# A change to a kernel

A Trainium2 kernel in Tile. Each change is traced through the code before it is run; then its result is given, and at the end why.

## The inputs

From the reference program:

~~~python
D_MODEL = 1024
BATCH = 1
SEQ = 1024
DEPTH = 1
HEAD_DIM = 64
HEADS_PER_GROUP = 4
DILATED_GROUPS = ((128, 1), (512, 4), (2048, 16))
N_ATTN_GROUPS = len(DILATED_GROUPS)
N_ATTN_HEADS = N_ATTN_GROUPS * HEADS_PER_GROUP
ATTN_WIDTH = N_ATTN_HEADS * HEAD_DIM
ATTN_OUT_WIDTH = HEADS_PER_GROUP * HEAD_DIM
BLOCK = 128
N_BUCKETS = 32
MAX_DISTANCE = 2048
NEG_INF = -1e30
SSM_GROUP = 16
SSM_WIDTH = 512
SSM_GROUPS = SSM_WIDTH // SSM_GROUP
SSM_STATE = 64
DT_MIN = 1e-3
DT_MAX = 1e-1
D_FF = 2816
EPS = 1e-6
IN_WIDTH = 3 * ATTN_WIDTH + SSM_WIDTH + 2 * D_MODEL
kernel_name = "hybrid_dilated_attn_s5_macaron"
~~~

The reference program's inputs, by name, type and shape:

~~~text
x: float32 [1, 1024, 1024]
ffn1_norm: float32 [1, 1024]
ffn1_w_gate: float32 [1, 1024, 2816]
ffn1_w_up: float32 [1, 1024, 2816]
ffn1_w_down: float32 [1, 2816, 1024]
mix_norm: float32 [1, 1024]
w_in: float32 [1, 1024, 4864]
gate_bias: float32 [1, 2048]
rel_bias_table: float32 [32, 12]
ssm_a_re: float32 [1, 32, 64]
ssm_a_im: float32 [1, 32, 64]
ssm_log_dt: float32 [1, 32]
ssm_b_re: float32 [1, 32, 64, 16]
ssm_b_im: float32 [1, 32, 64, 16]
ssm_c_re: float32 [1, 32, 16, 64]
ssm_c_im: float32 [1, 32, 16, 64]
ssm_d: float32 [1, 512]
ssm_w_glu: float32 [1, 512, 1024]
w_attn_branch: float32 [1, 256, 1024]
w_ssm_branch: float32 [1, 512, 1024]
w_out: float32 [1, 1024, 1024]
ffn2_norm: float32 [1, 1024]
ffn2_w_gate: float32 [1, 1024, 2816]
ffn2_w_up: float32 [1, 1024, 2816]
ffn2_w_down: float32 [1, 2816, 1024]
final_norm: float32 [1024]
~~~

## The kernel

This version passes the check below. Parts that the changes do not touch are left out, as marked.

~~~python
import math
from contextlib import ExitStack
import numpy as np
import concourse.bass as bass
import concourse.tile as tile
from concourse import mybir
from concourse._compat import with_exitstack
F32 = mybir.dt.float32
F32R = mybir.dt.float32r
I32 = mybir.dt.int32
AF = mybir.ActivationFunctionType
OP = mybir.AluOpType
AX = mybir.AxisListType
S = 1024
D = 1024
KD = 8
NT = 8
FF = 2816
NF = FF // 128
EPS = 1e-6
# ... lines 21 to 39 left out
def tile_layer(ctx: ExitStack, tc: tile.TileContext, w, out: bass.AP, taps=None):
    nc = tc.nc
    ctx.enter_context(tc.manual_schedule())
    consts = ctx.enter_context(tc.tile_pool(name="consts", bufs=1))
# ... lines 44 to 46 left out
    V, A, G, P = nc.vector, nc.scalar, nc.gpsimd, nc.tensor
    def bank(i):
        return ps.tile([128, 512], F32, name=f"bank{i}", tag=f"bank{i}")
    def slot(name, dt=F32):
        return sb.tile([128, 1024], dt, name=name, tag="g", bufs=41)
    def half_slot(name):
        return sb.tile([128, 512], F32, name=name, tag="h", bufs=15)
    def two(name):
        t = slot(name)
        return t[:, :512], t[:, 512:]
    def dt_(shape, name):
        return dram.tile(list(shape), F32, name=name)
    def split(hi, lo, src, scale=None, e=None):
        if scale is None:
            A.copy(out=hi, in_=src)
            (e or V).tensor_tensor(out=lo, in0=src, in1=hi.bitcast(F32), op=OP.subtract)
        else:
            A.activation(out=hi, in_=src, func=AF.Copy, scale=scale)
            V.scalar_tensor_tensor(lo, src, scale, hi.bitcast(F32), op0=OP.mult, op1=OP.subtract)
    pid = half_slot("pid")[:, :128]
    G.iota(pid, pattern=[[1, 128]], base=0, channel_multiplier=-1, allow_small_or_imprecise_dtypes=True)
    ident = consts.tile([128, 128], F32, name="ident")
    V.tensor_scalar(ident, pid, 0.0, None, op0=OP.is_equal)
    gains = consts.tile([128, 3, KD], F32, name="gains")
# ... lines 71 to 74 left out
    def load_to(n):
        while st["load"] < min(n, len(loads)):
            raws[st["load"]] = loads[st["load"]]()
            st["load"] += 1
    def pump(to):
        to = min(to, len(makes))
        while st["make"] < to:
            while st["pre"] < min(st["make"] + st["pre_ahead"], len(makes)):
                need, pre = makes[st["pre"]][:2]
                load_to(need)
                if pre:
                    pre()
                st["pre"] += 1
            units[st["make"]] = makes[st["make"]][2]()
            st["make"] += 1
            nx = makes[min(st["make"], len(makes) - 1)]
            load_to(nx[0] + min(st["rb"], nx[3]))
    def next_unit(ahead=None):
        n = st["use"]
        st["use"] += 1
        pump(n + 1 + (st["ahead"] if ahead is None else ahead))
        return units.pop(n)
    def pair(name):
        t = slot(name, F32R)
        return t[:, :512], t[:, 512:]
    def plain(dma):
        i = len(loads)
        def load():
            r = slot("wraw")
            dma(r)
            return r
        def make():
            hi, lo = slot("whi", F32R), slot("wlo", F32R)
            split(hi, lo, raws.pop(i), None, G)
            return hi, lo
        loads.append(load)
        makes.append((i + 1, None, make, 9))
    def small(src):
# ... lines 113 to 117 left out
        def make():
            p = pair("ap")
            split(p[0], p[1], raws.pop(i))
# ... lines 121 to 123 left out
    def cols(ap, c0, n=128):
        k = ap.shape[0] // 128
        src = ap.rearrange("(k p) c -> p k c", p=128)[:, :, c0:c0 + n]
        plain(lambda r: nc.sync.dma_start(out=r.rearrange("p (k c) -> p k c", k=k), in_=src))
    def mm3(pt, lhs, rhs, start, stop, more=False):
        P.matmul(pt, lhsT=lhs[0], rhs=rhs[0], start=start, stop=False, skip_group_check=more)
        P.matmul(pt, lhsT=lhs[0], rhs=rhs[1], start=False, stop=False, skip_group_check=more)
        P.matmul(pt, lhsT=lhs[1], rhs=rhs[0], start=False, stop=stop, skip_group_check=more)
    HALF = (slice(0, 512), slice(512, 1024))
    def proj(pt, u, rhs, off=0, step=128, k0=0, k1=None):
        n = len(rhs)
        for k in range(k0, n if k1 is None else k1):
            kk = slice(off + step * k, off + step * k + 128)
            mm3(pt, (u[0][:, kk], u[1][:, kk]), rhs[k], k == 0, k == n - 1)
# ... lines 138 to 144 stand in the diff
        if dve:
            V.tensor_tensor_reduce(o, x, x, 1.0, 0.0, OP.mult, OP.add, acc)
# ... lines 147 to 156 stand in the diff
            E.tensor_scalar(m, r, r, z, op0=OP.mult, op1=OP.mult)
            E.tensor_scalar(r, m, 1.5, r, op0=OP.add, op1=OP.mult)
    pend = []
    def settle(left=0):
        while len(pend) > left:
            pend.pop(0)()
    def norm_to(t):
        h, i = divmod(t, 4)
        V.tensor_scalar(XN[t], X[t], SS[h][:, 1, i:i + 1], None, op0=OP.mult)
    def rstd_first(h, i0, i1, E):
        y, r, m, _, z = (SS[h][:, i, i0:i1] for i in range(5))
        E.tensor_scalar(y, y, 1.0 / D, EPS, op0=OP.mult, op1=OP.add)
        E.tensor_scalar(z, y, -0.5, None, op0=OP.mult)
        E.tensor_scalar(r.bitcast(I32), y.bitcast(I32), -0.5, float(0x5F3759DF), op0=OP.mult, op1=OP.add)
        for _ in range(3):
            E.tensor_tensor(out=m, in0=r, in1=r, op=OP.mult)
            E.tensor_tensor(out=m, in0=m, in1=z, op=OP.mult)
            if E is V:
                E.scalar_tensor_tensor(r, m, 1.5, r, op0=OP.add, op1=OP.mult)
            else:
                E.tensor_scalar(m, m, 1.5, None, op0=OP.add)
                E.tensor_tensor(out=r, in0=m, in1=r, op=OP.mult)
    def norm_act(t):
        h, i = divmod(t, 4)
        A.activation(out=XN[t], in_=X[t], func=AF.Copy, scale=SS[h][:, 1, i:i + 1])
    def turned(h, k, b):
        pt = bank(b)
        for i in range(4):
# ... lines 185 to 256 stand in the diff
    def seven(ap, c0):
        c = {}
        def load(d2):
            def f():
                r = slot("wraw").rearrange("p (k c) -> p k c", k=4)
                src = ap[512 * d2:512 * d2 + 512, c0:c0 + 256].rearrange("(k p) c -> p k c", p=128)
                nc.sync.dma_start(out=r, in_=src)
                c[f"a1{d2 + 1}"], c[f"a2{d2 + 1}"] = r[:, :, :128], r[:, :, 128:]
                return None
            return f
        def comb(name, a, b, op, into=None):
            def f():
                o = c[into] if into else half_slot(name).rearrange("p (k c) -> p k c", k=4)
                V.tensor_tensor(out=o, in0=c[a], in1=c[b], op=op)
                c[name] = o
            return f
        pre = {"S2": (comb("S1", "a21", "a22", OP.add), comb("S2", "S1", "a11", OP.subtract)),
               "S3": (comb("S3", "a21", "a11", OP.subtract, "a21"),),
               "S4": (comb("S4", "a12", "S2", OP.subtract, "S2"),)}
        def make(name):
            def f():
                p = pair("wp")
                pv = [x.rearrange("p (k c) -> p k c", k=4) for x in p]
                split(pv[0], pv[1], c[name])
                if name == "S1":
                    del c["S1"]
                return p
# ... lines 284 to 286 left out
    def seven_units(ms):
# ... lines 288 to 290 left out
        for x, n in enumerate(FIRST):
            makes.extend((i + (j + 1 if x == 0 else len(us) + j + 1),) + m[2][n] + (min(x, 1) * 0,)
                         for j, m in enumerate(us))
        i = len(loads)
        for j, m in enumerate(us):
# ... lines 296 to 300 left out
    aD = dt_((NF // 2, 7, 128, 512), "aD")
    def ffn_units(i):
        g, u, d = (w[f"ffn{i}_w_{n}"][0] for n in ("gate", "up", "down"))
        ms = [seven(x, 256 * c) for c in range(NF // 2) for x in (g, u)]
        seven_units(ms)
        down_units(d, NF // 2, lambda n, c: small(aD[c, n]))
    MID = "in the middle of a product"
    def product(pt, a, b, new):
        for k in range(4):
            kk = slice(128 * k, 128 * k + 128)
            mm3(pt, (a[0][:, kk], a[1][:, kk]), b[k], new and k == 0, k == 3, not new)
            if k == 1:
                yield MID
# ... lines 314 to 316 left out
        def add(self, o, t, then=None):
# ... lines 318 to 327 left out
            while self:
                self.step()
    def sevens(H, second_half, n, banks, head_banks, spare, emit, each, scale=lambda m: None, freed=None):
        head = {}
        def keep(m, pt):
            s1 = half_slot("s1")
            if scale(m) is None:
                A.copy(out=s1, in_=pt)
            else:
                A.activation(out=s1, in_=pt, func=AF.Copy, scale=scale(m))
            return s1
        def plus(m, o, pt, t):
            if scale(m) is None:
# ... lines 341 to 355 stand in the diff
                next(second_half)
# ... lines 357 to 363 stand in the diff
        def used(m, name):
            if freed is not None and m == n - 1:
                del H[name]
                freed.append(name)
        def matrix(m):
            b0, b1, b2 = banks(m)
            if m in head:
                pa, s1 = head.pop(m)
                emit(m, (0, 0), pa, None)
            else:
                pa = bank(b0)
                yield from product(pa, next_unit(), H["b11"], True)
                used(m, "b11")
                s1 = keep(m, pa)
                yield
                px = bank(b1)
                yield from product(px, next_unit(), H["T2"], True)
                used(m, "T2")
                plus(m, s1, px, s1)
                yield
                yield from product(pa, next_unit(), H["b21"], False)
                used(m, "b21")
                emit(m, (0, 0), pa, None)
                yield
            py = bank(b2)
            yield from product(py, next_unit(), H["T1"], True)
            used(m, "T1")
# ... lines 391 to 393 left out
            pz = bank(b1)
            yield from product(pz, next_unit(), H["T3"], True)
            used(m, "T3")
            emit(m, (1, 1), pz, s2)
            yield
            yield from product(py, next_unit(), H["b22"], False)
            used(m, "b22")
            emit(m, (0, 1), py, s1)
            yield
            yield from product(pz, next_unit(), H["T4"], False)
            used(m, "T4")
            emit(m, (1, 0), pz, s1)
            yield
# ... lines 407 to 414 stand in the diff
        SG, late, AB, slow = {}, Stores(), {}, []
        def emit(m, blk, pt, sbf):
            c, up = divmod(m, 2)
            if not up:
                t = half_slot("sg")
                if sbf is None:
                    A.activation(out=t, in_=pt, func=AF.Silu)
                else:
                    V.tensor_tensor(out=t, in0=pt, in1=sbf, op=OP.add)
                    A.activation(out=t, in_=t, func=AF.Silu)
                SG[blk] = t
            else:
                t = SG.pop(blk)
# ... lines 428 to 434 left out
                if blk == (1, 0):
                    combine_left(c, dict(AB))
                    AB.clear()
        def combine_left(c, ab):
            def tt(o, a, b, op):
                def f():
                    if o == "S1":
                        ab["S1"], ab["S2"] = two("S12")
                    elif o not in ab:
                        ab[o] = half_slot(o)
                    G.tensor_tensor(out=ab[o], in0=ab[a], in1=ab[b], op=op)
                    store(o)
                return f
            def store(*names):
                late.extend((aD[c, LEFT.index(n)], ab[n]) for n in names)
            store((0, 0), (1, 0), (1, 1))
            slow.extend((tt("S1", (0, 1), (1, 1), OP.add), tt("S2", "S1", (0, 0), OP.subtract),
                         tt((0, 1), (0, 0), (0, 1), OP.subtract), tt("S4", (1, 0), "S2", OP.subtract)))
        def each():
# ... lines 454 to 460 stand in the diff
    LEFT = ((0, 0), (1, 0), "S2", "S1", "S4", (0, 1), (1, 1))
    def down_units(d, n, left):
        ev, od, t1 = {}, {}, {}
        def load(x, c, r):
            def f():
                x[c] = slot("wraw")
                nc.sync.dma_start(out=x[c], in_=d[128 * r:128 * r + 128, :])
            return f
        def tt(o, a, b, op):
            return lambda: G.tensor_tensor(out=o(), in0=a(), in1=b(), op=op)
        def t1_(c):
            def f():
                t1[c] = half_slot("T1")
                G.tensor_tensor(out=t1[c], in0=od[c][:, HALF[1]], in1=ev[c][:, HALF[0]], op=OP.subtract)
            return f
        for m in range(7):
            for c in range(n):
                def e(i, c=c):
                    return lambda: ev[c][:, HALF[i]]
                def o(i, c=c):
                    return lambda: od[c][:, HALF[i]]
                if m < 2:
                    loads.append(load((ev, od)[m], c, 2 * c + m))
                pre = {1: tt(e(1), o(1), e(1), OP.subtract), 2: tt(e(0), e(1), e(0), OP.add), 3: t1_(c),
                       4: tt(e(0), o(0), e(0), OP.subtract)}.get(m)
                raw = (e(0), o(0), e(0), lambda c=c: t1.pop(c), lambda c=c: od.pop(c)[:, HALF[1]], e(1),
                       lambda c=c: ev.pop(c)[:, HALF[0]])[m]
                def make(raw=raw):
                    p = pair("wp")
                    split(p[0], p[1], raw())
# ... lines 491 to 493 left out
    def down(n, src, scale, before, after, flag=None, tail=4):
        U1, U2, U4 = [{} for _ in range(3)]
        pts, late = {}, min(4, n - 1)
        def load_x_(h):
            for t in range(4 * h, 4 * h + 4):
                X[t] = slot("x")
                nc.sync.dma_start(out=X[t], in_=src(t))
        def onto(t, hh, v):
            V.scalar_tensor_tensor(X[t][:, HALF[hh]], v, scale, X[t][:, HALF[hh]], op0=OP.mult, op1=OP.add)
        def prod(m, side, new, tail, fin, first=None):
            U = {}
            def acc(c, i):
                wu, a = U[c]
                if new and c == 0:
                    pts[side, i] = bank(4 * side + i)
                tt = slice(128 * i, 128 * i + 128)
                mm3(pts[side, i], (a[0][:, tt], a[1][:, tt]), wu, new and c == 0, c == n - 1, not new)
            for c in range(n - tail):
                U[c] = next_unit(), next_unit()
                for i in range(4):
                    acc(c, i)
                del U[c]
# ... lines 516 to 518 left out
            for i in range(4):
                if first:
                    first(n - tail + i)
                for c in range(n - tail, n):
                    if i == 0:
                        U[c] = next_unit(), next_unit()
                    acc(c, i)
                fin(i, pts[side, i])
                yield
        def keep1(i, pt):
            U1[i], U2[i] = two("U")
            A.copy(out=U1[i], in_=pt)
        def keep(U):
            def f(i, pt):
                if i not in U:
                    U[i], U[i + 1] = two("U")
                V.tensor_tensor(out=U[i], in0=pt, in1=U1[i], op=OP.add)
# ... lines 536 to 539 left out
        def mix0(c):
            if c < 4:
                onto(c, 0, pts.pop((0, c)))
# ... lines 543 to 560 left out
        yield from prod(0, 0, True, 1, keep1)
        yield from prod(1, 0, False, 1, lambda i, pt: None)
        yield from prod(2, 1, True, 1, keep(U2))
        yield from prod(3, 1, False, 1, keep(U4), x0)
        yield from prod(4, 1, False, 4, end0, mix0)
        if flag is not None:
            flag.append(True)
        yield from prod(5, 0, True, 1, lambda i, pt: onto(4 + i, 1, pt), x1)
        yield from prod(6, 0, False, tail, end1, x1_done)
    def when(flag, gen):
        while not flag:
            yield
        yield from gen
    Ed = dt_((12, 128, 384), "Ed")
    def later(n, gen):
        for _ in range(n):
            yield
        yield from gen
    E1 = dt_((12, 384), "E1")
    def bias_tables():
        for g, d in enumerate(DIL):
            tab = consts.tile([4, NB], F32, name=f"tab{g}")
            A.dma_start(out=tab, in_=w["rel_bias_table"][:, 4 * g:4 * g + 4].rearrange("b h -> h b"),
                        allow_slow_non_contiguous=True)
            e = half_slot("e")[:4, :384]
            G.memset(e, NEG)
# ... lines 587 to 594 left out
            A.dma_start(out=E1[4 * g:4 * g + 4], in_=e)
            del e
            yield
        for _ in range(3):
            yield
        for h in range(12):
            A.dma_start(out=Ed[h], in_=E1[h:h + 1, :].to_broadcast([128, 384]))
            yield
    def bias_tile(g, hp):
# ... lines 604 to 607 left out
        if DIL[g] == 16:
            G.memset(t[64:128, :, 128:192], NEG)
# ... lines 610 to 623 left out
    def s5_base():
        zz = half_slot("z")
        z = [zz[:, 16 * i:16 * i + 16] for i in range(18)]
        zi = [zz[:, 288 + 16 * i:304 + 16 * i].bitcast(I32) for i in range(3)]
        lre, lim, ldt = z[0], z[1], z[2]
        raw = half_slot("raw")[:16, :384].rearrange("p (i x) -> p i x", i=3)
        A.dma_start(out=raw[:, 0], in_=w["ssm_a_re"][0].rearrange("(p a) n -> p (a n)", a=2))
        A.dma_start(out=raw[:, 1], in_=w["ssm_a_im"][0].rearrange("(p a) n -> p (a n)", a=2))
        ld = sb.tile([16, 2], F32, name="ld", tag="ld")
        A.dma_start(out=ld, in_=w["ssm_log_dt"][0].rearrange("(p a) -> p a", a=2))
        A.dma_start(out=DC, in_=w["ssm_d"][0].rearrange("(u p) -> p u", p=128), allow_slow_non_contiguous=True)
        bq = [half_slot("bq")[:, :256].rearrange("p (a c) -> p a c", c=16) for _ in range(2)]
        for i, nm in enumerate(("ssm_b_re", "ssm_b_im")):
            A.dma_start(out=bq[i], in_=bass.AP(tensor=w[nm].tensor, offset=w[nm].offset,
                                               ap=[[16, 128], [2048, 16], [1, 16]]))
        for _ in range(5):
            yield
        for a in range(2):
            nc.vector.tensor_copy(out=raw[:, 2, a * 64:(a + 1) * 64], in_=ld[:, a:a + 1].to_broadcast([16, 64]))
        yield
        pt = bank(7)
        for i in range(3):
            P.transpose(pt[:, i * 16:i * 16 + 16], raw[:, i, :], ident[:16, :16])
# ... lines 647 to 650 left out
        V = _Recorder(nc.vector, ops)
        ct = half_slot("ct")
        def tt(o, a, b, op):
            V.tensor_tensor(out=o, in0=a, in1=b, op=op)
        def rne(o, x, scale):
            V.tensor_scalar(o, x, scale, None, op0=OP.mult)
# ... lines 657 to 666 left out
        def exp_(o, x, k, r, t):
# ... lines 668 to 678 left out
            tt(k, k, t, OP.subtract)
# ... lines 680 to 709 left out
        V.tensor_scalar(c, c, 1.0, None, op0=OP.add)
        V.tensor_copy(out=zi[1], in_=k)
        V.tensor_scalar(zi[2], zi[1], 1, None, op0=OP.bitwise_and)
        V.tensor_copy(out=b1, in_=zi[2])
        V.tensor_scalar(zi[2], zi[1], 2, None, op0=OP.bitwise_and)
        ss, sc = z[12], z[13]
        V.tensor_copy(out=ss, in_=zi[2])
        tt(sc, ss, b1, OP.add)
        V.tensor_scalar(ss, ss, -1.0, 1.0, op0=OP.mult, op1=OP.add)
        V.tensor_scalar(z[14], sc, 1.0, None, op0=OP.is_ge)
        V.tensor_scalar(sc, sc, 3.0, None, op0=OP.is_lt)
# ... lines 721 to 743 left out
        tt(ci, ci, z[10], OP.subtract)
        V.reciprocal(out=den, in_=den)
        tt(cr, cr, den, OP.mult)
        tt(ci, ci, den, OP.mult)
        def cmul(o, a, b, shape):
# ... lines 749 to 755 left out
            tt(o[0], o[0], tv, OP.subtract)
# ... lines 757 to 789 left out
        V.tensor_copy(out=AIS[:, 1], in_=AW[:, 1, :, 0])
        V.tensor_reduce(out=DEL, in_=ident.rearrange("p (g c) -> p c g", c=16), axis=AX.X, op=OP.add)
# ... lines 792 to 806 left out
        for _ in range(4):
# ... lines 808 to 820 left out
    def s5_tile(ut):
# ... lines 822 to 834 left out
        W, CA = two("W"), slot("CA")
# ... lines 836 to 839 left out
        for o, X_, lo, sg in ((W, BB, 0, 1), (CAv, CT, 1, -1)):
# ... lines 841 to 869 left out
        V.tensor_copy(out=ks[:, 144:256], in_=pk[:, 16:128])
# ... lines 871 to 904 left out
        E = m12[:, 256:384].rearrange("p (i q k) -> p i q k", i=2, q=4)
        V.tensor_copy(out=E[:, :, :, 0:15], in_=Vr[:, :, :, 0:15, T5 - 1])
# ... lines 907 to 915 left out
        t2 = half_slot("t2")[:, :480].rearrange("p (q k m) -> p q k m", q=4, k=15)
# ... lines 917 to 929 left out
        pts = (bank(6), bank(7))
# ... lines 931 to 948 left out
    def s5_all():
        for ut in range(4):
            for _ in s5_tile(ut):
                late5.step()
                yield
        while len(saved) < 22:
            yield
        fetch(0, "vqk")
        late5.flush()
        done["s5"] = 4
# ... lines 959 to 970 left out
    def attention():
        I, SS, PP, EX = {}, {}, {}, {}
        def nk(it, b):
            return 256 if (it % 3 == 0 and b > 0) or (it % 3 == 1 and b % 2) else 128
        def scores(it, b):
# ... lines 976 to 981 left out
            pts = [t[:, 256 * (b % 2):256 * (b % 2) + n] for t in I["pts"]]
# ... lines 983 to 1082 left out
    def combine(hp):
# ... lines 1084 to 1100 left out
        V.tensor_tensor(out=nat(M, 4), in0=nat(R[0][:, 0], 4), in1=vw(R[1][:, 0], 4), op=OP.max)
        V.tensor_tensor(out=nat(M, 16), in0=nat(M, 16), in1=vw(R[2][:, 0], 16), op=OP.max)
        for g, d in enumerate(DIL):
            V.tensor_tensor(out=nat(Eg[:, g], d), in0=vw(R[g][:, 0], d), in1=nat(M, d), op=OP.subtract)
        A.activation(out=Eg, in_=Eg, func=AF.Exp)
# ... lines 1106 to 1108 left out
        V.tensor_tensor(out=nat(M, 4), in0=nat(R[0][:, 1], 4), in1=vw(R[1][:, 1], 4), op=OP.add)
        V.tensor_tensor(out=nat(M, 16), in0=nat(M, 16), in1=vw(R[2][:, 1], 16), op=OP.add)
        V.reciprocal(out=M, in_=M)
# ... lines 1112 to 1123 left out
        for g, d in enumerate(DIL):
            u, al = slot("uo"), slot("al")
# ... lines 1126 to 1134 left out
            G.tensor_tensor(out=o if g == 0 else al, in0=u, in1=al, op=OP.mult)
            yield
            if g:
                G.tensor_tensor(out=nat(o, d), in0=nat(o, d), in1=vw(al, d), op=OP.add)
            yield
        oT[hp] = (slot("ohi", F32R), slot("olo", F32R))
        split(oT[hp][0], oT[hp][1], o, 0.5)
        yield
    def att_all():
        while done["s5"] < 4:
            yield
        for _ in range(6):
            yield
        yield from attention()
    def att_sum(hp):
# ... lines 1150 to 1152 left out
        yield from combine(hp)
# ... lines 1154 to 1161 left out
    def project(H, second_half, freed):
        tiles, late = {}, Stores()
        def emit(m, blk, pt, t):
            n, i = MATS[m]
            j, h = blk
            if n == "g":
                gt, c = half_slot("gt"), 2 * i + j
                if t is None:
                    A.activation(out=gt, in_=pt, func=AF.Identity, bias=gbias[:, c:c + 1])
                else:
                    V.scalar_tensor_tensor(gt, pt, gbias[:, c:c + 1], t, op0=OP.add, op1=OP.add)
                late.add(Gd[c][:, HALF[h]], gt)
                return
            if h == 0 and j == 0:
                tiles[m, 0], tiles[m, 1] = slot("pr"), slot("pr")
            dst = tiles[m, j]
            if n == "u":
                dst = dst.rearrange("p (j m) -> p m j", j=T5)[:, 64 * h:64 * h + 64, ::-1]
                def nat(x):
                    return x.rearrange("p (m j) -> p m j", j=T5)
            else:
                d = DIL[i]
                r = 512 // d
                dst = (dst if d == 1 else t_order(dst, d))[:, r * h:r * h + r]
                def nat(x):
                    return x if d == 1 else x.rearrange("p (i r) -> p i r", r=d)
            if t is None:
                A.activation(out=dst, in_=nat(pt), func=AF.Copy, scale=0.125 if n == "q" else 1.0)
            elif n == "q":
                V.scalar_tensor_tensor(dst, nat(pt), 0.125, nat(t), op0=OP.mult, op1=OP.add)
            else:
                V.tensor_tensor(out=dst, in0=nat(pt), in1=nat(t), op=OP.add)
            if blk in ((0, 1), (1, 0)):
                if n == "u":
                    o, key = Ud[2 * i + j], ("u", 2 * i + j)
                else:
                    o, key = Pd[n][i + 3 * j], (n, i + 3 * j)
                late.add(o, tiles.pop((m, j)), lambda: saved.add(key))
        yield from sevens(H, second_half, len(MATS), lambda m: ((0, 1, 2), (3, 2, 0), (4, 0, 3), (5, 3, 1))[m] if m < HEADS
                          else tuple((3 * m + i) % 4 for i in range(3)), (0, 3, 4, 5), (2, 1, 6, 7),
                          emit, late.step, lambda m: 0.125 if MATS[m][0] == "q" else None, freed)
        late.flush()
# ... lines 1204 to 1206 left out
            def f(r):
                rv = r.rearrange("p (k a c) -> p k a c", k=4, a=2)
                for a in range(2):
                    nc.sync.dma_start(out=rv[:, :, a, :], in_=gl.rearrange("(k p) c -> p k c", p=128)
                                      [:, :, 512 * a + 128 * o:512 * a + 128 * o + 128])
# ... lines 1212 to 1220 left out
    def tanh_half(o, x):
        A.activation(out=o, in_=x, func=AF.Tanh, scale=0.5)
    def gated(o, pt, t):
        V.scalar_tensor_tensor(o, t, 1.0, pt, op0=OP.add, op1=OP.mult)
    ys = [[None] * 4, [None] * 4]
    def ssm_in(k):
        raw = slot("yr")
        nc.sync.dma_start(out=raw, in_=Yd[k])
        yield
        yield
        src = raw.rearrange("p (j m) -> p m j", j=T5)
        for h in range(2):
            p = ys[h][k] = pair("yp")
            pv = [x.rearrange("p (m j) -> p m j", j=T5) for x in p]
            split(pv[0], pv[1], src[:, 64 * h:64 * h + 64], None, G)
        yield
    def ssm_out():
        def gate(m):
            MS[m] = slot("gs")
            nc.sync.dma_start(out=MS[m], in_=Gd[8 + m])
        y2 = [[], []]
        for o in range(4):
            u = next_unit()
# ... lines 1244 to 1246 left out
            for h in range(2):
                pg = bank(h)
# ... lines 1249 to 1254 left out
            for h in range(2):
                pv = bank(2 + h)
# ... lines 1257 to 1260 left out
                p = pair("y2p")
                split(p[0], p[1], sg[h], 0.25)
                y2[h].append(p)
                yield
        for h in range(2):
            ys[h].clear()
        for m in range(8):
            if m % 2 == 0:
                ws = next_unit()
# ... lines 1270 to 1272 left out
            for h in range(2):
                pss = bank(2 * (m % 2) + h)
# ... lines 1275 to 1277 left out
                gated(MS[m][:, HALF[h]], pss, MS[m][:, HALF[h]])
                yield
    raw_m = [{} for _ in range(KD // 2)]
    def out_operands(wo):
        wr = {}
        def load(k):
            def f():
                wr[k] = slot("wraw")
                nc.sync.dma_start(out=wr[k], in_=wo[128 * k:128 * k + 128, :])
            return f
        def left(k, h):
            def make():
                p = pair("ap")
                split(p[0], p[1], raw_m[k // 2].pop((k % 2, h)))
                return p
            makes.append((len(loads), None, make, 9))
        def right(k, hh):
            def make():
                p = pair("wp")
                split(p[0], p[1], wr[k][:, HALF[hh]])
                if hh:
                    del wr[k]
                return p
            makes.append((len(loads), None, make, 9))
        for k in range(KD):
# ... lines 1303 to 1306 left out
        for k in range(KD):
            left(k, 1)
    def out_product(src, before, after, flag):
        W, L, pts = {}, {}, {}
        def load_x_(h):
            for t in range(4 * h, 4 * h + 4):
                X[t] = slot("x")
                nc.sync.dma_start(out=X[t], in_=src(t))
        def acc(hh, i, k):
            if k == 0:
                pts[hh, i] = bank(4 * hh + i if flag == [] else i)
            tt = slice(128 * i, 128 * i + 128)
            mm3(pts[hh, i], (L[k][0][:, tt], L[k][1][:, tt]), W[k, hh], k == 0, k == KD - 1)
        def done_(t, hh):
            V.tensor_tensor(out=X[t][:, HALF[hh]], in0=pts.pop((hh, t % 4)), in1=X[t][:, HALF[hh]], op=OP.add)
            (after if hh else before)(t, hh)
        tail = 2
        for k in range(KD):
            if k == 1:
                load_x_(0)
            W[k, 0], W[k, 1], L[k] = next_unit(), next_unit(), next_unit()
            if k < KD - tail:
                for hh in range(2):
                    for i in range(4):
                        acc(hh, i, k)
                    yield
                del L[k]
        for i in range(4):
            for hh in range(2):
                for k in range(KD - tail, KD):
                    acc(hh, i, k)
                done_(i, hh)
            yield
        L.clear()
        flag.append(True)
        for hh in range(2):
            tail = 4 if hh else 1
            for k in range(KD):
                if hh == 0:
                    L[k] = next_unit(2)
                    if k == 1:
                        load_x_(1)
                if k < KD - tail:
                    for i in range(4):
                        acc(hh, i, k)
                    del W[k, hh]
                    if hh:
                        del L[k]
                        pump(st["make"] + 1)
                    yield
            for i in range(4):
                for k in range(KD - tail, KD):
                    acc(hh, i, k)
                done_(4 + i, hh)
                if hh:
                    pump(st["make"] + 1)
                if hh or i == 3:
                    yield
            for k in range(KD - tail, KD):
                del W[k, hh]
    def attn_out():
        ga = {}
        def gate(m):
            ga[m] = slot("ga")
# ... lines 1371 to 1373 left out
        for m in range(8):
            if m % 4 == 0:
                wa = next_unit()
# ... lines 1377 to 1380 left out
            for h in range(2):
                pa = bank((2 * m + h) % 4)
                proj(pa, wa, [tuple(x[:, HALF[h]] for x in oT[i]) for i in range(2)], 128 * (m % 4), 512)
                g = raw_m[m // 2][m % 2, h] = gm[:, HALF[h]]
                gated(g, pa, g)
                G.tensor_tensor(out=g, in0=g, in1=ms[:, HALF[h]], op=OP.add)
            yield
    X1, X2 = dt_((8, 128, 1024), "X1"), dt_((8, 128, 1024), "X2")
    def run(main, *side, often=()):
        side = list(side)
        for x in main:
            for s in list(side):
                if (x != MID or s in often) and next(s, "end") == "end":
                    side.remove(s)
        return side
    pace = [2]
    def fast(gen):
        n = 0
        while True:
            n += pace[0]
            while n >= 8:
                n -= 8
                if next(gen, "end") == "end":
                    return
            yield
    def drain(side):
        while side:
            for s in list(side):
                if next(s, "end") == "end":
                    side.remove(s)
    def tile_of(ap):
        return lambda t: ap[t]
    xin = w["x"][0].rearrange("(t p) d -> t p d", p=128)
    def load_x(h):
        for i in range(4):
            X[4 * h + i] = slot("x")
            nc.sync.dma_start(out=X[4 * h + i], in_=xin[4 * h + i])
    load_x(0)
    nc.sync.dma_start(out=gains[:, 0], in_=w["ffn1_norm"][0].rearrange("(k p) -> p k", p=128),
                      allow_slow_non_contiguous=True)
    ffn_units(1)
# ... lines 1422 to 1429 stand in the diff
        gain_in(1, "mix_norm")
        gain_in(2, "ffn2_norm")
        G.dma_start(out=gbias, in_=w["gate_bias"][0].rearrange("(m p) -> p m", p=128), allow_slow_non_contiguous=True)
        yield
    def sq_first(t, hh):
        squares(t, HALF[hh], 3)
# ... lines 1436 to 1442 stand in the diff
                del X[t]
            pend.append(g)
            settle(1)
# ... lines 1446 to 1487 stand in the diff
    half0 = []
    drain(run(down(NF // 2, tile_of(xin), 0.5, *normed(X1), half0),
              when(half0, later(13, h_seven(0, 1, (4, 5, 6, 7), H)))))
    st.update(ahead=2, rb=3)
    pace[0] = 10
    freed = []
    def ssm_first(k):
        while len(freed) < k + 1:
# ... lines 1496 to 1502 stand in the diff
    pace[0] = 16
    side = run(ssm_out(), *side, often=(att,))
    drain(side)
    drain(run(attn_out()))
    oT.clear()
    H = {}
    half0 = []
    st.update(ahead=7, pre_ahead=2)
# ... lines 1511 to 1517 stand in the diff
        squares(t, HALF[hh], 3)
        V.tensor_tensor(out=X[t][:, HALF[hh]], in0=X[t][:, HALF[hh]], in1=fg[:, HALF[hh]], op=OP.mult)
    def to_out(t, hh):
        squares(t, HALF[hh], 0)
        h, i = divmod(t, 4)
        rstd(t, V if t > 3 else G)
        def g():
            r, o = SS[h][:, 1, i:i + 1], out[0, t * 128:(t + 1) * 128]
            A.activation(out=XN[t][:, HALF[1 - hh]], in_=X[t][:, HALF[1 - hh]], func=AF.Copy, scale=r)
            V.scalar_tensor_tensor(XN[t][:, HALF[hh]], X[t][:, HALF[hh]], r, fg[:, HALF[hh]],
                                   op0=OP.mult, op1=OP.mult)
            nc.sync.dma_start(out=o[:, HALF[hh]], in_=XN[t][:, HALF[hh]])
            A.dma_start(out=o[:, HALF[1 - hh]], in_=XN[t][:, HALF[1 - hh]])
        pend.append(g)
        settle(1 if t < 7 else 2)
    drain(run(down(NF // 2, tile_of(X2), 0.5, gain_first, to_out, tail=6)))
# ... lines 1534 to 1538 left out
def kernel(**inputs):
# ... lines 1540 to 1542 left out
    from concourse import mybir as _mybir
    from concourse.bass_utils import run_bass_kernel_spmd as _run
# ... lines 1545 to 1551 left out
    o = nc.dram_tensor("out_0_dram", (1, S, D), _mybir.dt.float32, kind="ExternalOutput").ap()
# ... lines 1553 to 1556 left out
~~~

## The check

Each version is built for the chip and then run in the instruction-level simulator with its race detector on. The run must end, and the outputs must be finite and agree with the reference within bounds. A version can fail by a data race, a semaphore race, a deadlock, NaN or inf, wrong values, a read of memory that it has not written, or a refusal by the build. The simulator fills memory that was never written with NaN and refuses most reads of bytes that still belong to an earlier tile. Tile gives a tile its slot at its first write; tiles of one tag take their slots in the order in which the code first writes them, while other ready work may be reordered; a deadlock over slots is found when the kernel is built.

## Change 1, to the kernel above

~~~diff
--- before.py
+++ after.py
@@ -138,7 +138,7 @@
     X, XN, SS = {}, {}, {}
     def squares(t, cs, i, dve=False):
         if t not in XN:
-            if t % 4 == 0:
+            if not any(u // 4 == t // 4 for u in XN):
                 SS[t // 4] = sb.tile([128, 5, 4], F32, name="ss", tag="ss", bufs=2)
             XN[t] = slot("xn")
         o, x, acc = XN[t][:, cs], X[t][:, cs], SS[t // 4][:, i, t % 4:t % 4 + 1]
@@ -147,10 +147,18 @@
         else:
             A.activation(out=o, in_=x, func=AF.Square, accum_out=acc)
         if i == 3:
-            (V if t > 3 else G).tensor_scalar(acc, acc, 1.0 / D, EPS, op0=OP.mult, op1=OP.add)
+            G.tensor_scalar(acc, acc, 1.0 / D, EPS, op0=OP.mult, op1=OP.add)
     def rstd(t, E):
         y, r, m, p, z = (SS[t // 4][:, i, t % 4:t % 4 + 1] for i in range(5))
         E.tensor_scalar(y, y, 1.0 / D, p, op0=OP.mult, op1=OP.add)
+        E.tensor_scalar(z, y, -0.5, None, op0=OP.mult)
+        E.tensor_scalar(r.bitcast(I32), y.bitcast(I32), -0.5, float(0x5F3759DF), op0=OP.mult, op1=OP.add)
+        for _ in range(3):
+            E.tensor_scalar(m, r, r, z, op0=OP.mult, op1=OP.mult)
+            E.tensor_scalar(r, m, 1.5, r, op0=OP.add, op1=OP.mult)
+    def rstd_one(t, E):
+        y, r, m, _, z = (SS[t // 4][:, i, t % 4:t % 4 + 1] for i in range(5))
+        E.tensor_scalar(y, y, 1.0 / D, EPS, op0=OP.mult, op1=OP.add)
         E.tensor_scalar(z, y, -0.5, None, op0=OP.mult)
         E.tensor_scalar(r.bitcast(I32), y.bitcast(I32), -0.5, float(0x5F3759DF), op0=OP.mult, op1=OP.add)
         for _ in range(3):
@@ -185,72 +193,91 @@
             P.transpose(pt[:, i * 128:(i + 1) * 128], XN[4 * h + i][:, k * 128:(k + 1) * 128], ident)
         return pt
     def h_seven(h, gi, banks, H, pts=None):
-        def put(name, k, f, e=None):
-            p = pair(name)
-            split(p[0], p[1], f, None, e)
-            H[name][k] = p
         F = H.setdefault("F", {})
-        def first_blocks(k):
-            F["T1", k], F["T4", k] = two("F1")
+        def pair_of(n, k):
+            H[n][k] = p = pair(n)
+            return p
+        def from_bank(n, k, pt, row):
+            p, g = pair_of(n, k), gains[:, gi, row:row + 1]
+            A.activation(out=p[0], in_=pt, func=AF.Copy, scale=g)
+            return lambda: V.scalar_tensor_tensor(p[1], pt, g, p[0].bitcast(F32), op0=OP.mult, op1=OP.subtract)
+        def from_raw(n, k, f):
+            p = pair_of(n, k)
+            A.copy(out=p[0], in_=f)
+            return lambda: V.tensor_tensor(out=p[1], in0=f, in1=p[0].bitcast(F32), op=OP.subtract)
+        def raw(n, k):
+            if k % 2 == 0:
+                F[n, k], F[n, k + 1] = two("F")
+            return F[n, k]
+        def whole(k, pt):
+            return from_bank(("b11", "b21")[k // 4], k % 4, pt, k)
+        def keep_raw(k, pt):
+            A.activation(out=raw(("T3", "T4")[k // 4], k % 4), in_=pt, func=AF.Copy, scale=gains[:, gi, k:k + 1])
         if h == 0:
             settle()
             H.update({n: [None] * 4 for n in ("b11", "b21", "b22", "T1", "T2", "T3", "T4")})
-            for k in range(KD):
-                n = ("b11", "b21")[k // 4]
-                pt = pts[k] if pts else turned(h, k, banks[k % len(banks)])
-                H[n][k % 4] = hi, lo = pair(n)
-                A.activation(out=hi, in_=pt, func=AF.Copy, scale=gains[:, gi, k:k + 1])
-                if not pts:
-                    if k < 4:
-                        first_blocks(k)
-                    A.activation(out=F[("T1", "T4")[k // 4], k % 4], in_=pt, func=AF.Copy, scale=gains[:, gi, k:k + 1])
-                V.scalar_tensor_tensor(lo, pt, gains[:, gi, k:k + 1], hi.bitcast(F32), op0=OP.mult, op1=OP.subtract)
-                if k % 2:
-                    yield
+            if pts:
+                for k in range(4):
+                    whole(k, pts[k])()
+                for k in range(3):
+                    keep_raw(k, pts[k])
+                yield
+                k7 = turned(h, 7, 2)
+                lo7 = whole(7, k7)
+                lo7()
+                keep_raw(3, pts[3])
+                yield
+                raw("T4", 0), raw("T4", 2)
+                lo6 = whole(6, pts[6])
+                keep_raw(7, k7)
+                lo6()
+                keep_raw(6, pts[6])
+                yield
+                los = [whole(k, pts[k]) for k in (4, 5)]
+                for f in los:
+                    f()
+                for k in (4, 5):
+                    keep_raw(k, pts[k])
+            else:
+                for k in range(KD):
+                    pt = turned(h, k, banks[k % len(banks)])
+                    lo = whole(k, pt)
+                    keep_raw(k, pt)
+                    lo()
+                    if k % 2:
+                        yield
             for i in range(4):
                 del XN[i]
             return
-        t2 = [slot("t2") for _ in range(2)]
-        T2 = [t2[k // 2][:, HALF[k % 2]] for k in range(4)]
-        def tt(e, o, a, b, op=OP.subtract):
-            e.tensor_tensor(out=o, in0=a, in1=b, op=op)
-        if gi == 0:
-            for k in range(4):
-                first_blocks(k)
-            for n, o in (("b11", "T1"), ("b21", "T4")):
-                for k in range(4):
-                    hi, lo = H[n][k]
-                    tt(G, F[o, k], hi.bitcast(F32), lo.bitcast(F32), OP.add)
-                yield
         settle()
         for k in range(4):
-            g1 = gains[:, gi, k:k + 1]
-            F["T3", k], F["b22", k] = two("F2")
             p1, p2 = (turned(h, 4 * j + k, banks[(2 * k + j) % len(banks)]) for j in range(2))
-            A.activation(out=F["b22", k], in_=p2, func=AF.Copy, scale=gains[:, gi, 4 + k:5 + k])
-            V.scalar_tensor_tensor(F["T1", k], p1, g1, F["T1", k], op0=OP.mult, op1=OP.subtract)
-            tt(V, T2[k], F["b22", k], F["T1", k])
-            put("T2", k, T2[k])
-            V.scalar_tensor_tensor(F["T3", k], p1, g1, F["b22", k], op0=OP.mult, op1=OP.subtract)
+            b22 = from_bank("b22", k, p2, 4 + k)
+            V.scalar_tensor_tensor(raw("T1", k), p1, gains[:, gi, k:k + 1], F["T3", k], op0=OP.mult, op1=OP.subtract)
+            V.scalar_tensor_tensor(raw("T2", k), p2, gains[:, gi, 4 + k:5 + k], F["T1", k], op0=OP.mult, op1=OP.subtract)
+            T2 = from_raw("T2", k, F["T2", k])
             if k == 3:
                 for i in range(4, 8):
                     del XN[i]
             yield
+            b22()
+            T2()
+            yield
         H["go"] = True
-        yield
         for k in range(4):
-            put("T1", k, F["T1", k])
-            put("T3", k, F["T3", k])
-            del F["T1", k], F["T3", k]
-            tt(V, F["T4", k], F["T4", k], T2[k])
-        yield
-        del t2, T2
-        for i in range(2):
-            for k in (2 * i, 2 * i + 1):
-                put("b22", k, F["b22", k])
-                put("T4", k, F["T4", k])
-                del F["b22", k], F["T4", k]
-            yield
+            lo = from_raw("T1", k, F["T1", k])
+            V.tensor_tensor(out=F["T3", k], in0=F["T3", k], in1=F["T2", k], op=OP.subtract)
+            lo()
+            yield
+        for k in range(4):
+            lo = from_raw("T3", k, F["T3", k])
+            V.tensor_tensor(out=F["T4", k], in0=F["T4", k], in1=F["T2", k], op=OP.subtract)
+            lo()
+            yield
+        for k in range(4):
+            from_raw("T4", k, F["T4", k])()
+            yield
+        F.clear()
     HEADS = 4
     FIRST = ("a11", "a12", "S2")
     SEVEN = ("a11", "S2", "a12", "S1", "S3", "S4", "a22")
@@ -341,15 +368,19 @@
                 V.tensor_tensor(out=o, in0=pt, in1=t, op=OP.add)
             else:
                 V.scalar_tensor_tensor(o, pt, scale(m), t, op0=OP.mult, op1=OP.add)
+        def stepped(gen):
+            for x in gen:
+                next(second_half, None)
+                yield x
         def first(ms):
             for m in ms:
                 pa = bank(head_banks[m])
-                yield from product(pa, next_unit(), H["b11"], True)
+                yield from stepped(product(pa, next_unit(), H["b11"], True))
                 head[m] = (pa, keep(m, pa))
                 next(second_half, None)
                 yield
             for m in ms:
-                yield from product(head[m][0], next_unit(), H["b21"], False)
+                yield from stepped(product(head[m][0], next_unit(), H["b21"], False))
                 next(second_half, None)
                 yield
             while "go" not in H:
@@ -357,7 +388,7 @@
                 yield
             for m in ms:
                 px = bank(spare[m])
-                yield from product(px, next_unit(), H["T2"], True)
+                yield from stepped(product(px, next_unit(), H["T2"], True))
                 plus(m, head[m][1], px, head[m][1])
                 next(second_half, None)
                 yield
@@ -407,8 +438,8 @@
         yield from first(range(HEADS))
         for m in range(n):
             for x in matrix(m):
+                next(second_half, None)
                 if x != MID:
-                    next(second_half, None)
                     each()
                 yield x
     def gate_up(H, second_half):
@@ -454,7 +485,7 @@
             if slow:
                 slow.pop(0)()
             late.step()
-        yield from sevens(H, second_half, NF, lambda m: (0, 2, 4) if m % 2 == 0 else (1, 3, 5), (0, 1, 6, 7), (4, 2, 3, 5), emit, each)
+        yield from sevens(H, second_half, NF, lambda m: (0, 2, 4) if m % 2 == 0 else (1, 3, 5), (7, 0, 1, 6), (4, 2, 3, 5), emit, each)
         while slow:
             slow.pop(0)()
         late.flush()
@@ -1422,8 +1453,9 @@
     mixer_units()
     out_units()
     ffn_units(2)
+    load_to(2)
+    load_x(1)
     load_to(HEADS)
-    load_x(1)
     def gain_in(i, nm):
         G.dma_start(out=gains[:, i], in_=w[nm][0].rearrange("(k p) -> p k", p=128), allow_slow_non_contiguous=True)
     def other_gains():
@@ -1436,7 +1468,7 @@
     def normed(keep, norm=norm_to):
         def f(t, hh):
             squares(t, HALF[hh], 0)
-            rstd(t, V if t > 3 else G)
+            rstd(t, G)
             nc.sync.dma_start(out=keep[t], in_=X[t])
             def g():
                 norm(t)
@@ -1446,42 +1478,49 @@
         return sq_first, f
     H = {}
     ALL = slice(0, D)
-    pts = [bank(k) for k in range(KD)]
+    pts = [bank(k) for k in range(KD - 1)]
     def turn_first(i):
-        for k in range(KD):
-            P.transpose(pts[k][:, i * 128:(i + 1) * 128], XN[i][:, k * 128:(k + 1) * 128], ident)
+        for k, pt in enumerate(pts):
+            P.transpose(pt[:, i * 128:(i + 1) * 128], XN[i][:, k * 128:(k + 1) * 128], ident)
     squares(0, ALL, 0)
-    rstd_first(0, 0, 1, V)
+    rstd_one(0, V)
     norm_to(0)
     turn_first(0)
     squares(1, ALL, 0)
-    rstd_first(0, 1, 2, G)
+    rstd_one(1, G)
     for t in (2, 3):
         squares(t, ALL, 0)
     norm_act(1)
     turn_first(1)
-    rstd_first(0, 2, 4, V)
-    norm_to(2)
-    norm_act(3)
+    for t in (2, 3):
+        rstd_one(t, V)
+        norm_to(t)
+        turn_first(t)
     for i in range(4):
         del X[i]
-    turn_first(2)
-    turn_first(3)
     pump(1)
-    for i, _ in enumerate(h_seven(0, 0, None, H, pts)):
-        if i in (1, 3):
-            pump(1 + (i + 1) // 2)
-    del pts
+    start = h_seven(0, 0, None, H, pts)
+    next(start)
+    pump(3)
+    for t in (4, 5):
+        squares(t, ALL, 0, True)
     def late_half():
-        for t in range(4, 8):
-            squares(t, ALL, 0, t & 1)
+        next(start)
+        yield
+        next(start)
+        pump(4)
+        for t in (6, 7):
+            squares(t, ALL, 0)
+        yield
+        next(start, None)
+        yield
         rstd_first(1, 0, 4, V)
         yield
         for t in range(4, 8):
             (norm_to, norm_act)[t % 2](t)
             del X[t]
-        for _ in range(1):
-            yield
+        yield
+        yield
         yield from h_seven(1, 0, (2, 3, 4, 5), H)
     drain(run(gate_up(H, late_half()), later(30, other_gains()), later(40, bias_tables()), later(50, s5_base())))
     H = {}
@@ -1496,7 +1535,7 @@
             yield
         yield from ssm_in(k)
     att = fast(att_all())
-    side = run(project(H, later(0, h_seven(1, 1, (1, 2, 6, 7), H)), freed), s5_all(),
+    side = run(project(H, later(6, h_seven(1, 1, (1, 2, 6, 7), H)), freed), s5_all(),
                att, att_sum(0), att_sum(1),
                *(ssm_first(k) for k in range(4)),
                often=(att,))
@@ -1511,7 +1550,7 @@
     drain(run(out_product(tile_of(X1), *normed(X2, norm_act), half0),
               when(half0, later(9, h_seven(0, 2, (4, 5, 6, 7), H)))))
     st.update(ahead=4, rb=4, pre_ahead=2)
-    drain(run(gate_up(H, later(1, h_seven(1, 2, (2, 3, 4, 5), H)))))
+    drain(run(gate_up(H, later(7, h_seven(1, 2, (2, 3, 4, 5), H)))))
     fg = slot("fgain")
     A.dma_start(out=fg, in_=w["final_norm"][None, :].to_broadcast([128, D]))
     def gain_first(t, hh):
~~~

### Trace

1. The diff, hunk by hunk.
 - `squares`: the condition that creates `SS[t // 4]` (tag `ss`, bufs 2) changes. The `i == 3` scaling and `rstd` in `normed` now always run on G.
 - New `rstd_one`: reads `SS` column 0 and uses a constant `EPS` addend.
 - `h_seven`: new helpers `pair_of`, `from_bank`, `from_raw`, `raw`, `whole`, `keep_raw`. Raw blocks T3/T4 stay in `F` (tag `g`, two halves of 512 per slot). The `pts` branch is reordered, with `turned(h, 7, 2)` on bank 2.
 - `h_seven`, second half: T1, T2, T3 and T4 are formed in place in `F`, with a different yield cadence.
 - `sevens`: `stepped` and the matrix loop advance `second_half` at MID as well.
 - `gate_up`: head banks `(7, 0, 1, 6)`, spare banks unchanged.
 - Top level: load order, seven banks in `pts`, generator `start`, a new `late_half`, and new `later` counts.

2. `SS` creation. `squares(0, ALL, 0)` finds XN empty, so SS[0] is made and then XN[0]. Tiles 1 to 3 find group 0 present. `squares(4, ...)` runs while XN 0..3 exist; none has `u // 4 == 1`, so SS[1] is made. Tile 5 finds 4. `h_seven` deletes XN of one half before that half is squared again in the later stages. The old and new conditions agree there.

3. `rstd_one` names y, r, m, _, z as columns 0 to 4. y was written by the square's accumulator; z, r and m are each written before being read. G takes only `tensor_scalar` with `[128,1]` SBUF scalars, a form the old `rstd` on G already used. No PSUM operand reaches G.

4. Is bank 2 free when `k7 = turned(h, 7, 2)` is written? The first `next(start)` runs `whole(k, pts[k])()` for k = 0..3 and `keep_raw(k, pts[k])` for k = 0, 1, 2. The last reader of pts[2] therefore precedes the transposes in program order, and Tile's release depends on all accessors. Banks 0, 1 and 2 are done at that point; 3, 4, 5 and 6 still hold data.

5. Head banks against `start`. The calls to `late_half` go by number.
 - #1, MID of head 0 (bank 7, never in `pts`): k7, `whole(7)`, `keep_raw(3, pts[3])`.
 - #2, after head 0: the k = 6 and 7 part, `pump(4)`, squares 6 and 7.
 - #3, MID of head 1 (bank 0, already read out): k = 4 and 5, then XN 0..3 deleted.
 - #4: `rstd_first`. #5: norms of 4..7. #6 and #7: bare yields. #8, after head 3 (bank 6, read out in #2): `h_seven(1, ...)` begins on banks 2, 3, 4, 5.
 Head 2 takes bank 1. b21 is complete after #3, before its first product. `product(..., H["b11"])` finds all four entries from the first `next(start)`. Bank order closes.

6. Heads against later banks: heads sit in 7, 0, 1, 6. `spare` uses 4, 2, 3, 5, and matrix(0..3) with a popped head use only b1 and b2, i.e. 2/4 or 3/5. Matrix 4 reopens bank 0 after matrix(1) has emitted head 1. No overlap is printed.

7. Now the names in `F`. The helper is
 `if k % 2 == 0: F[n, k], F[n, k + 1] = two("F")`
 followed by `return F[n, k]`. There is no test whether the key exists: every even call makes a new tile and rebinds both keys.
 T3 in the `pts` branch: `keep_raw(0)` allocates for 0 and 1, `keep_raw(1)` uses its half, `keep_raw(2)` allocates for 2 and 3, and `keep_raw(3)` in #1 uses the second half. Each even call comes once and first, so all four blocks are kept.

8. T4 in the `pts` branch, call #2. The line `raw("T4", 0), raw("T4", 2)` creates tile P for (T4,0),(T4,1) and tile Q for (T4,2),(T4,3). Then:
 - `keep_raw(7, k7)` evaluates `raw("T4", 3)`; 3 is odd, so it returns Q[:, 512:], and ACT writes block 7 there.
 - `keep_raw(6, pts[6])` evaluates `raw("T4", 2)`; 2 is even, so `two("F")` runs again. Tile R is made, F["T4",2] = R[:, :512] and F["T4",3] = R[:, 512:]. ACT writes only R[:, :512].
 The pre-allocation looks meant to let the odd block come first, but the second even call undoes it. Q[:, 512:] holds the data and no name reaches it.

9. Does anything write R[:, 512:] later? `keep_raw(4)` calls `raw("T4", 0)` and replaces P by a new tile; `keep_raw(5)` writes that tile's second half. That pair is complete. Nothing else in the h == 0 branch names (T4,3). In the second half `raw` is called for T1 and T2 only, so (T4,3) stays bound to R[:, 512:]. `F` is the same dictionary through `H.setdefault("F", {})`, and H is the same object in both calls.

10. First read. In `h_seven(1, 0, ...)`, the third loop at k = 3 runs
 `V.tensor_tensor(out=F["T4", k], in0=F["T4", k], in1=F["T2", k], op=OP.subtract)`.
 in0 is R[:, 512:], 128 × 512 fp32 that tile R never wrote. Either those bytes were never written at all or they belong to the slot's earlier tile. This read is unconditional in stage one; afterwards `from_raw("T4", 3, ...)` would feed H["T4"][3] to every T4 product.

11. The non-`pts` branch (gi = 1 and 2) calls `keep_raw` for k = 0..7 in order, so even always precedes odd and no rebinding harms it. In the second half `raw("T1", k)` and `raw("T2", k)` are each called once per k in rising order. T3[k] is read by the T1 line before T3[k] -= T2[k]. Those are sound.

12. Could something earlier fail? The slot total of tag `g` (41) cannot be formed, since `makes` and unit lines are left out. P and Q are abandoned early: P is never written and so takes no slot, while Q's last access is `keep_raw(7)`. R adds one slot about where Q ends, so there is no clear growth. In the h == 1 branch the raw blocks in `F` replace the earlier `t2` and F2 storage, and b22 is split straight from its bank. No printed cycle appears. `stepped` uses `next(second_half, None)`, and the bare `next` in the `go` loop runs before `go` is set, when the generator is unfinished.

13. Weighing. The banks, statistics and stepping close on the printed lines. The read in step 10 happens on every schedule, inside the first feed-forward. A slot deadlock at build is only possible, not shown. The forecast is a read by the Vector engine of the half slot bound to F["T4", 3], which its tile never wrote, refused by the simulator, or otherwise seen as NaN from the fill.

Verdict before the run: it reads memory that it has not written, or goes out of bounds (chance of passing: 4 in 100).

### Result

The version read memory that it had not written, or went out of bounds.

~~~text
RuntimeError: Attempt to read data for sbuf tensor F_279 (id: 57) accessed memory that's uninitialized
~~~

## Trying a fix

Steps 8 to 10 found it: F_279 (id 57), a tile named "F", fits R, whose second half stays bound to F["T4", 3] unwritten. The repair must allocate each pair once. The key test in raw does so for every caller and keeps the odd-first order.

~~~diff
--- before.py
+++ after.py
@@ -207,5 +207,5 @@
             return lambda: V.tensor_tensor(out=p[1], in0=f, in1=p[0].bitcast(F32), op=OP.subtract)
         def raw(n, k):
-            if k % 2 == 0:
+            if (n, k) not in F:
                 F[n, k], F[n, k + 1] = two("F")
             return F[n, k]
~~~

Both T4 pairs now keep the tiles made by the pre-allocation, so blocks 7 and 6 fill the two halves of Q, and 4 and 5 those of P. Other callers meet the even index first, so each still gets one tile. One fewer tile of tag g is written. What remains is a fault that the early stop hid: a race on left-out lines. None appears in the printed ones. Chance of passing: 83 in 100.

The patched version passed the check.

The run confirms that allocating each pair once removes the unwritten read, with no second fault behind it that the check reports; the patched version was not run on a chip. The patch cures the fault: block 7 stays reachable under `F["T4", 3]`. It adds no order and gives up no part of the change. Every printed call reaches the same `raw`, so no other place needs mending. The one-line hunk was the whole patch.

## Why change 1 failed

A key names the tile of its last binding, so a helper that binds two keys must not bind them again while a half already written is still to be read, whichever half is asked for first. The calls of `raw` decide this. Before the change `first_blocks(k)` bound its keys once for each k, with no parity to depend on.

A chip would be harmed too, by the code: the real block sits where no name reaches, and the T4 operand is formed from whatever bytes the unwritten half of R holds (not run).

The trace in hindsight. The forecast was right and reached the real cause. Step 8 decided it, with steps 9 and 10 following the unwritten half to its read.

Step 5 is false in "#6 and #7: bare yields. #8, after head 3". After the norms `late_half` has two bare yields; call 5 ends at the first and call 6 at the second, so call 7 enters `h_seven`, at the MID of head 3. Banks 2, 3, 4, 5 are free of heads then too, so its conclusion stands. Step 1 is loose in "T1, T2, T3 and T4 are formed in place in `F`": only T3 and T4 are updated in place, while `raw("T1", k)` and `raw("T2", k)` write new tiles. The finding does not rest on this.

Of the alternatives in step 10, the message names uninitialized memory. The slot deadlock left open in step 12, where `makes` and unit lines are left out, did not occur: the failing version reached the simulator, and the patched version passed.

To carry over. When a helper allocates a pair on one parity and a change makes the odd half come first, list every call in execution order and check which tile each key names at its write and at its later read; an early allocation helps only if no later call binds the pair again, which a test for an existing key ensures.
